# A change to a kernel

A Trainium2 kernel in raw Bass. Each change is traced through the code before it is run; then its result is given, and at the end why.

## The inputs

From the reference program:

~~~python
D_MODEL = 1024
BATCH = 1
SEQ = 2048
DEPTH = 1
CHUNK = 64
HEAD_DIM = 64
SB_WIDTH = D_MODEL // 2
N_SB_HEADS = SB_WIDTH // HEAD_DIM
POOL_WINDOWS = (2, 4, 8, 16)
N_POOL_GROUPS = len(POOL_WINDOWS)
POOL_WIDTH = D_MODEL // 2
POOL_GROUP_DIM = POOL_WIDTH // N_POOL_GROUPS
N_BRANCHES = 2
MIX_PROJ_WIDTH = 3 * SB_WIDTH + POOL_WIDTH + N_BRANCHES * D_MODEL
Q_BLOCK = 128
N_EXPERT_GROUPS = 4
EXPERTS_PER_GROUP = 8
N_EXPERTS = N_EXPERT_GROUPS * EXPERTS_PER_GROUP
TOP_K_INNER = 2
D_EXPERT = D_MODEL // 2
MOE_BLOCK = 256
N_MOD = 6
EPS = 1e-6
kernel_name = 'hybrid_stickbreak_pool_hmoe_block'
_drawn_inputs = setup_inputs
def setup_inputs(seed: int = 0) -> dict:
    key = jax.random.key(seed)
    ks = jax.random.split(key, 20)
    f32 = jnp.float32
    def nrm(k, shape, scale):
        return jax.random.normal(k, shape, f32) * scale
    L = DEPTH
    return {
        'x': nrm(ks[0], (BATCH, SEQ, D_MODEL), 1.0),
        'c': nrm(ks[1], (BATCH, D_MODEL), 1.0),
        'norm1_g': 1.0 + nrm(ks[2], (L, D_MODEL), 0.05),
        'norm2_g': 1.0 + nrm(ks[3], (L, D_MODEL), 0.05),
        'w_ada': nrm(ks[4], (L, D_MODEL, N_MOD * D_MODEL), 0.5 * D_MODEL ** -0.5),
        'b_ada': nrm(ks[5], (L, N_MOD * D_MODEL), 0.01),
        'w_in': nrm(ks[6], (L, D_MODEL, MIX_PROJ_WIDTH), D_MODEL ** -0.5),
        'pool_w': nrm(ks[7], (L, N_POOL_GROUPS, POOL_GROUP_DIM, POOL_GROUP_DIM), POOL_GROUP_DIM ** -0.5),
        'pool_scale': 1.0 + nrm(ks[8], (L, POOL_WIDTH), 0.1),
        'w_branch_sb': nrm(ks[9], (L, SB_WIDTH, D_MODEL), SB_WIDTH ** -0.5),
        'w_branch_pool': nrm(ks[10], (L, POOL_WIDTH, D_MODEL), POOL_WIDTH ** -0.5),
        'w_out': nrm(ks[11], (L, D_MODEL, D_MODEL), D_MODEL ** -0.5),
        'w_route_group': nrm(ks[12], (L, D_MODEL, N_EXPERT_GROUPS), D_MODEL ** -0.5),
        'b_route_group': nrm(ks[13], (L, N_EXPERT_GROUPS), 0.01),
        'w_route_expert': nrm(ks[14], (L, N_EXPERT_GROUPS, D_MODEL, EXPERTS_PER_GROUP), D_MODEL ** -0.5),
        'b_route_expert': nrm(ks[15], (L, N_EXPERT_GROUPS, EXPERTS_PER_GROUP), 0.01),
        'w_exp_gate': nrm(ks[16], (L, N_EXPERTS, D_MODEL, D_EXPERT), D_MODEL ** -0.5),
        'w_exp_up': nrm(ks[17], (L, N_EXPERTS, D_MODEL, D_EXPERT), D_MODEL ** -0.5),
        'w_exp_down': nrm(ks[18], (L, N_EXPERTS, D_EXPERT, D_MODEL), D_EXPERT ** -0.5),
        'norm_f_g': 1.0 + nrm(ks[19], (D_MODEL,), 0.05),
    }
def setup_inputs(seed=0):
    import zlib
    import numpy as np
    out = dict(_drawn_inputs(seed))
    spreads = {}
    factors = {'norm1_g': 4.256,
     'norm2_g': 3.151,
     'b_ada': 4.518,
     'pool_scale': 3.355,
     'b_route_group': 8.0,
     'b_route_expert': 8.0}
    for name, (base, spread) in spreads.items():
        noise = np.random.default_rng([zlib.crc32(name.encode()), seed]).standard_normal(out[name].shape)
        drawn = base * np.exp(spread * noise) if base else spread * noise
        out[name] = __import__('jax').numpy.asarray(drawn.astype(out[name].dtype))
    for name, factor in factors.items():
        out[name] = (out[name] * factor).astype(out[name].dtype)
    return out
~~~

## The kernel

This version passes the check below. Parts that the changes do not touch are left out, as marked.

~~~python
from contextlib import ExitStack
import concourse.bass as bass
from concourse import mybir
ALU = mybir.AluOpType
ACT = mybir.ActivationFunctionType
AX_X = mybir.AxisListType.X
F32 = mybir.dt.float32
I32 = mybir.dt.int32
U32 = mybir.dt.uint32
F32R = mybir.dt.float32r
ds = bass.ds
P = 128
SEQ, D = 2048, 1024
KD = D // P
TILES = SEQ // P
BANK = 512
HD = 64
SBW = D // 2
PAIRS = SBW // P
POOLW = D // 2
GROUPS = 4
# ... lines 22 to 24 left out
EG, EPG = 4, 8
NE = EG * EPG
F = D // 2
KF = F // P
BLOCKS = 2 * SEQ // P + NE
K_OFF, V_OFF, P_OFF, GS_OFF, GP_OFF = SBW, 2 * SBW, 3 * SBW, 3 * SBW + POOLW, 3 * SBW + POOLW + D
class Scope:
# ... lines 32 to 34 left out
    def sb(self, name, shape, dt=F32):
        return self.stack.enter_context(self.nc.sbuf_tensor(f"{self.tag}_{name}", shape, dt))
    def ps(self, name, shape, dt=F32):
        return self.stack.enter_context(self.nc.psum_tensor(f"{self.tag}_{name}", shape, dt))
    def sem(self, name):
        handle = self.stack.enter_context(self.nc.semaphore(f"{self.tag}_{name}"))
        self.numbers.append(handle.num)
        return handle
    def sems(self, name, n):
        return [self.sem(f"{name}{k}") for k in range(n)]
# ... lines 45 to 52 left out
def constants_phase(nc, const):
    with ExitStack() as stack:
        s = Scope(nc, stack, "cst")
        filled, cut, ints, floats = s.sem("filled"), s.sem("cut"), s.sem("ints"), s.sem("floats")
# ... lines 57 to 59 left out
        def _(pool):
            pool.memset(const["ident"][:], 0.0).then_inc(filled, 1)
            pool.memset(const["before"][:], 1.0).then_inc(filled, 1)
            pool.memset(const["ones"][:], 1.0).then_inc(filled, 1)
# ... lines 64 to 70 left out
            pool.affine_select(out=const["causal"][:, 0:P], in_=const["causal"][:, 0:P],
                               compare_op=ALU.is_gt, fill=1.0, base=0, pattern=[[1, P]],
                               channel_multiplier=-1).then_inc(cut, 1)
            pool.iota(iota_i[:], [[1, P]], base=0, channel_multiplier=0).then_inc(ints, 1)
            pool.iota(const["rows"][:], [[P, TILES]], base=0, channel_multiplier=1).then_inc(ints, 1)
            pool.wait_ge(ints, 2)
# ... lines 77 to 149 stand in the diff
        PARTS = ("high", "low")
        x, h = s.sb("x", [P, 2, D]), s.sb("h", [P, 2, D])
        junk = s.sb("junk", [P, D])
        ssq, rms, rstd = s.sb("ssq", [P, 2]), s.sb("rms", [P, 2]), s.sb("rstd", [P, 2])
        raw = s.sb("raw", [P, 2, KD, P])
        w = [s.sb(f"w_{part}", [P, GROUPS, KD, P], F32R) for part in PARTS]
        w2, p_scale = s.sb("w2", [P, GROUPS, P]), s.sb("p_scale", [P, GROUPS])
        piece = [s.sb(f"piece_{part}", [P, RING, BANK], F32R) for part in PARTS]
        pT = s.sb("pT", [P, 2, GROUPS, L])
        sums, mean, inv = s.sb("sums", [P, 2, L]), s.sb("mean", [P, 2, BANK]), s.sb("inv", [P, PAD])
        opT = s.sb("opT", [P, 2, BANK])
        turned = s.ps("turned", [P, KD * P])
        proj, mapped = s.ps("proj", [P, GROUPS, BANK]), s.ps("mapped", [P, 2, BANK])
        x_loaded, raw_loaded, small_loaded, stored = s.sems("x_loaded", 2), s.sems("raw_loaded", 2), s.sem("small_loaded"), s.sems("stored", 2)
        ssq_done, rms_done, rstd_done, scaled, h_done = (s.sem("ssq_done"), s.sem("rms_done"), s.sem("rstd_done"),
                                                         s.sem("scaled"), s.sem("h_done"))
        turn_done, hT_done, w_high, w_low = s.sem("turn_done"), s.sem("hT_done"), s.sem("w_high"), s.sem("w_low")
        piece_high, piece_low, piece_used = s.sem("piece_high"), s.sem("piece_low"), s.sem("piece_used")
        pT_done, filled, sums_done, mean_done = s.sem("pT_done"), s.sem("filled"), s.sem("sums_done"), s.sem("mean_done")
# ... lines 169 to 175 stand in the diff
                    if project_first and 0 <= i - 1 < CHUNKS:
                        project(i - 1, q)
                    if i < CHUNKS and norm:
                        norm(i * TC + q)
                    if not project_first and 0 <= i - 1 < CHUNKS and project:
                        project(i - 1, q)
                    if 0 <= i - 2 < CHUNKS and pool:
                        pool(i - 2, q)
                if 0 <= i - 1 < CHUNKS and project_end:
                    project_end(i - 1)
                if 0 <= i - 2 < CHUNKS and pool_end:
                    pool_end(i - 2)
        def behind(work):
            return {"pool": lambda i, q: work(i, q - 2) if q >= 2 else None,
                    "pool_end": lambda i: [work(i, g) for g in (GROUPS - 2, GROUPS - 1)]}
        def tokens(i):
            c = CHUNKS - 1 - i
            return slice(c * BANK, (c + 1) * BANK)
        @block.sync
        def _(sp):
            def load_x(n):
                if n >= 2:
                    sp.wait_ge(scaled, n - 1)
                t = TILES - 1 - n
                sp.dma_start(x[:, n % 2], ins["x"][0, t * P:(t + 1) * P, :]).then_inc(x_loaded[n % 2], 16)
                if n < GROUPS:
                    if n >= 2:
                        sp.wait_ge(w_low, n - 1)
                    sp.dma_start(raw[:, n % 2], w_in[:, :, P_OFF + n * P:P_OFF + (n + 1) * P]).then_inc(raw_loaded[n % 2], 16)
                if n == GROUPS:
# ... lines 206 to 218 stand in the diff
        def _(pe):
            def turn(n):
                pe.wait_ge(h_done, n + 1)
                if n:
                    pe.wait_ge(hT_done, n)
                for k in range(KD):
                    mm = pe.transpose(turned[:, k * P:(k + 1) * P], h[:, n % 2, k * P:(k + 1) * P], const["ident"][:])
                mm.then_inc(turn_done, 1)
            def project(i, q):
                if i == 0 and q == 0:
                    pe.wait_ge(w_low, GROUPS)
                if i and q == 0:
                    pe.wait_ge(pT_done, i * (GROUPS + 1) - 1)
                for k in (2 * q, 2 * q + 1):
                    n = i * KD + k
                    pe.wait_ge(piece_low, n + 1)
                    for g in range(GROUPS):
                        for a, b in ((0, 0), (0, 1), (1, 0)):
                            mm = pe.matmul(proj[:, g], w[a][:, g, k], piece[b][:, n % RING],
                                           start=(k == 0 and a + b == 0), stop=(k == KD - 1 and a == 1))
                    mm.then_inc(piece_used, 1)
# ... lines 240 to 245 stand in the diff
                    pe.wait_ge(small_loaded, 32)
                pe.wait_ge(mean_done, n + 1)
                if n >= 2:
                    pe.wait_ge(opT_done, n - 1)
                pe.matmul(mapped[:, n % 2], w2[:, g], mean[:, n % 2], start=True, stop=True).then_inc(map_done, 1)
            schedule(norm=turn, project=project, pool=pool, pool_end=lambda i: map_group(i, GROUPS - 1))
        @block.scalar
        def _(act):
            def square(n):
# ... lines 255 to 259 left out
                act.activation(rms[:, n % 2:n % 2 + 1], ssq[:, n % 2:n % 2 + 1], ACT.Sqrt, bias=const["eps"][:],
                               scale=1.0 / D).then_inc(rms_done, 1)
            def norm(n):
                if n + 1 < TILES:
                    square(n + 1)
                if n < GROUPS:
                    act.wait_ge(raw_loaded[n % 2], 16 * (n // 2 + 1))
                    act.copy(w[0][:, n], raw[:, n % 2]).then_inc(w_high, 1)
                t = TILES - 1 - n
                act.wait_ge(turn_done, n + 1)
                act.copy(hT[:, :, t * P:(t + 1) * P], turned[:].rearrange("p (k t) -> p k t", k=KD)).then_inc(hT_done, 1)
            def project(i, q):
                act.wait_ge(hT_done, (i + 1) * TC)
                for k in (2 * q, 2 * q + 1):
                    n = i * KD + k
                    if n >= RING:
                        act.wait_ge(piece_used, n - RING + 1)
                    act.copy(piece[0][:, n % RING], hT[:, k, tokens(i)]).then_inc(piece_high, 1)
            def take(i):
                act.wait_ge(piece_used, (i + 1) * KD)
                if i >= 2:
                    act.wait_ge(mean_done, (i - 1) * GROUPS)
                for g in range(GROUPS):
                    act.copy(pT[:, i % 2, g, 0:BANK], proj[:, g]).then_inc(pT_done, 1)
                if i:
                    act.wait_ge(pT_done, i * (GROUPS + 1) - 1)
                    act.copy(pT[:, i % 2, :, BANK:L], pT[:, 1 - i % 2, :, 0:PAD]).then_inc(pT_done, 1)
            def finish(i, g):
                n = i * GROUPS + g
                if n == 0:
                    act.wait_ge(small_loaded, 32)
                if n >= 2:
# ... lines 292 to 305 stand in the diff
            def chained(ins_):
                nonlocal done
                done += 1
                ins_.then_inc(sums_done, 1)
                dve.wait_ge(sums_done, done)
            def low(out, source, high, sem):
                dve.tensor_tensor(out, source, high.bitcast(F32), ALU.subtract).then_inc(sem, 1)
            def norm(n):
                u = n % 2
                dve.wait_ge(rms_done, n + 1)
                dve.reciprocal(rstd[:, u:u + 1], rms[:, u:u + 1]).then_inc(rstd_done, 1)
                dve.wait_ge(rstd_done, n + 1)
                if n >= 2:
                    dve.wait_ge(turn_done, n - 1)
# ... lines 320 to 328 stand in the diff
            def project(i, q):
                for k in (2 * q, 2 * q + 1):
                    n = i * KD + k
                    dve.wait_ge(piece_high, n + 1)
                    low(piece[1][:, n % RING], hT[:, k, tokens(i)], piece[0][:, n % RING], piece_low)
            def means(i, g):
                n = i * GROUPS + g
                width = WINDOWS[g]
                if n == 0:
                    dve.wait_ge(filled, 1 + PAD)
                if g == 0:
                    dve.wait_ge(pT_done, (i + 1) * (GROUPS + 1) - 1)
                if n:
                    dve.wait_ge(mean_done, n)
                p = pT[:, i % 2, g]
                src, length = p, L
                for level in range(g + 1):
                    out = sums[:, level % 2]
                    length -= 1 << level
                    chained(dve.tensor_tensor(out[:, 0:length], src[:, 0:length], src[:, 1 << level:length + (1 << level)], ALU.add))
                    src = out
                if n >= 2:
                    dve.wait_ge(map_done, n - 1)
                m = mean[:, n % 2]
                whole = BANK - (width - 1 if i == 0 else 0)
                op = dve.scalar_tensor_tensor(m[:, 0:whole], src[:, 0:whole], 1.0 / width, p[:, 0:whole], ALU.mult, ALU.subtract)
                if i == 0:
                    chained(op)
                    chained(dve.tensor_tensor(m[:, whole:BANK], src[:, whole:BANK], inv[:, PAD - (width - 1):PAD], ALU.mult))
# ... lines 358 to 364 stand in the diff
    RING = 3
    steps = []
    for q in range(TILES):
        for k in range(q, TILES, CHUNK):
            steps.append((q, k, min(CHUNK, TILES - k), k == q, k + CHUNK >= TILES))
    N = len(steps)
    PIECES = CHUNKS * KD
    last_step = {q: n for n, (q, _, _, _, last) in enumerate(steps) if last}
    PIECES_AT = (24, 27, 30)
    with ExitStack() as stack:
        s = Scope(nc, stack, "att")
        PARTS = ("high", "low")
        raw = s.sb("raw", [P, KD, P])
        w = [s.sb(f"w_{part}", [P, 3, KD, P], F32R) for part in PARTS]
        piece = [s.sb(f"piece_{part}", [P, RING, BANK], F32R) for part in PARTS]
# ... lines 380 to 389 left out
        z = s.ps("z", [P, 4, BANK])
        turned = s.ps("turned", [P, 2, BANK])
        acc = s.ps("acc", [P, 2, BANK])
        banks = ((z[:, 0], z[:, 1], z[:, 2]), (z[:, 3], turned[:, 0], turned[:, 1]))
# ... lines 394 to 399 left out
        o_done, o_stored = s.sem("o_done"), s.sems("o_stored", 2)
        w_in = ins["w_in"][0].rearrange("(k p) n -> p k n", p=P)
        block = stack.enter_context(nc.Block())
        def at(g, n, h):
            return g * (2 * N) + (2 * n + h + 1)
# ... lines 405 to 408 left out
        def _(pool):
            with pool.Fori(1, PAIRS) as g:
                for j, off in enumerate((0, K_OFF, V_OFF)):
                    pool.wait_ge(w_low, g * 3 + j)
                    pool.dma_start(raw[:], w_in[:, :, ds(g * P + off, P)]).then_inc(w_loaded, 16)
                    pool.wait_ge(w_loaded, g * 48 + (16 * (j + 1) - 48))
                    pool.wait_ge(piece_used, g * PIECES + RING)
# ... lines 416 to 420 left out
        def _(pe):
            pe.sem_inc(piece_used, RING)
            pe.wait_ge(v_pad, 1)
            with pe.Fori(0, PAIRS) as g:
                pe.wait_ge(w_low, g * 3 + 3)
                def turn_dv(c):
                    pe.wait_ge(dvT_done, g * CHUNKS + (c + 1))
                    if c >= 2:
                        pe.wait_ge(dv_done, g * CHUNKS + (c - 1))
                    for t in range(CHUNK):
                        mm = pe.transpose(acc[:, c % 2, t * P:(t + 1) * P], dvT[:, c % 2, t * P:(t + 1) * P], const["ident"][:])
                    mm.then_inc(dv_turned, 1)
                for c in range(CHUNKS):
                    if c >= 2:
                        pe.wait_ge(high_done, g * (7 * CHUNKS) + 7 * (c - 1))
                        pe.wait_ge(low_done, g * (4 * CHUNKS) + 4 * (c - 1))
                    for k in range(KD):
                        n = c * KD + k
                        pe.wait_ge(piece_low, g * PIECES + (n + 1))
                        for j in range(3):
                            for a, b in ((0, 0), (0, 1), (1, 0)):
                                mm = pe.matmul(banks[c % 2][j], w[a][:, j, k], piece[b][:, n % RING],
                                               start=(k == 0 and a + b == 0), stop=(k == KD - 1 and a == 1))
                        mm.then_inc(piece_used, 1)
# ... lines 445 to 448 left out
                pe.wait_ge(high_done, g * (7 * CHUNKS) + 7 * (CHUNKS - 1))
                pe.wait_ge(low_done, g * (4 * CHUNKS) + 4 * (CHUNKS - 1))
                def scores(n):
                    q, k, m, _, _ = steps[n]
                    for h in range(2):
                        if n >= 2:
                            pe.wait_ge(stay_done, at(g, n - 2, h))
# ... lines 456 to 458 left out
                def turn(n):
                    m = steps[n][2]
                    for h in range(2):
                        pe.wait_ge(prod_done, at(g, n, h))
                        if n >= 1:
                            pe.wait_ge(prodT_done, at(g, n - 1, h))
                        for b in range(m):
                            mm = pe.transpose(turned[:, h, b * P:(b + 1) * P], prod[:, h, n % 2, b * P:(b + 1) * P],
                                              const["ident"][:])
                        mm.then_inc(turn_done, 1)
                def weigh(n):
                    q, k, m, first, last = steps[n]
                    for h in range(2):
                        if first and q:
                            pe.wait_ge(o_done, g * TILES + (q + 1))
                        pe.wait_ge(prodT_done, at(g, n, h))
                        if first:
                            pe.matmul(acc[:, h, 0:HD], vT[side(h), q * P:q * P + 1].to_broadcast([HD, P]),
                                      const["ident"][side(h), side(h)], start=True, stop=False)
                        for b in range(m):
                            mm = pe.matmul(acc[:, h, 0:HD], prodT[n % 2][h][:, b * P:(b + 1) * P],
                                           dv[:, k + b, h * HD:(h + 1) * HD], start=False, stop=(last and b == m - 1))
                        mm.then_inc(pv_done, 1)
                scores(0)
                pe.wait_ge(high_done, g * (7 * CHUNKS) + 7 * CHUNKS)
                pe.wait_ge(low_done, g * (4 * CHUNKS) + 4 * CHUNKS)
                turn_dv(CHUNKS - 2)
                turn_dv(CHUNKS - 1)
                pe.wait_ge(dv_done, g * CHUNKS + CHUNKS)
                for n in range(N):
                    if n + 1 < N:
# ... lines 490 to 493 left out
                weigh(N - 1)
# ... lines 495 to 503 left out
        def _(act):
            def split_piece(g, n):
                act.wait_ge(piece_used, g * PIECES + (n + 1))
                act.copy(piece[0][:, n % RING], columns(n)).then_inc(piece_high, 1)
            def take(g, c):
                tokens = slice(c * BANK, (c + 1) * BANK)
                act.wait_ge(piece_used, g * PIECES + (RING + KD * (c + 1)))
                q_bank, k_bank, v_bank = banks[c % 2]
                for h in range(2):
                    act.copy(q_sides[h][side(h), tokens], q_bank[side(h)]).then_inc(high_done, 1)
                for h in range(2):
                    act.copy(k_twice[h][side(h), tokens], k_bank[side(h)]).then_inc(high_done, 1)
                for h in range(2):
                    act.copy(k_twice[h][side(h, other=True), tokens], k_bank[side(h)]).then_inc(high_done, 1)
                act.copy(vT[:, tokens], v_bank).then_inc(high_done, 1)
                if c >= 2:
                    copy_dv(g, c - 2)
            def copy_dv(g, c):
                act.wait_ge(dv_turned, g * CHUNKS + (c + 1))
                act.copy(dv[:, c * CHUNK:(c + 1) * CHUNK].rearrange("p t n -> p (t n)"), acc[:, c % 2]).then_inc(dv_done, 1)
# ... lines 524 to 531 left out
            with act.Fori(0, PAIRS) as g:
                projections(act, g, split_piece, take)
                def stays(n):
                    m = steps[n][2]
                    for h in range(2):
# ... lines 537 to 539 left out
                        act.activation(stay[:, h, n % 2, 0:m * P], z[:, 2 * (n % 2) + h, 0:m * P], ACT.Sigmoid,
                                       scale=-HD ** -0.5).then_inc(stay_done, 1)
# ... lines 542 to 557 left out
        def _(dve):
# ... lines 559 to 563 left out
            def take(g, c):
                tokens = slice(c * BANK, (c + 1) * BANK)
# ... lines 566 to 628 left out
def branches_phase(nc, ins, const, hT, o_dram, opT_dram, mT_dram):
    NB, TB, KS = SEQ // BANK, BANK // P, SBW // P
    UNITS = 2 * KD
    with ExitStack() as stack:
        s = Scope(nc, stack, "mix")
        PARTS = ("high", "low")
# ... lines 635 to 640 left out
        opT = [s.sb(f"opT_{part}", [P, KS, BANK], F32R) for part in PARTS]
        gate, part = s.sb("gate", [P, 2, BANK]), s.sb("part", [P, 2, BANK])
        mT = s.sb("mT", [P, BANK])
        gate_ps, branch_ps, turned = s.ps("gate_ps", [P, 2, BANK]), s.ps("branch_ps", [P, 2, BANK]), s.ps("turned", [P, 2, BANK])
        w_loaded, o_loaded, op_loaded, stored = s.sems("w_loaded", 2), s.sems("o_loaded", 2), s.sems("op_loaded", 2), s.sem("stored")
# ... lines 646 to 672 left out
        def _(pe):
            def product(to, w, x, blocks, before=None):
                for k in range(blocks):
# ... lines 676 to 679 left out
                    mm = pe.matmul(to, w[1][:, k], x[0][:, k], start=False, stop=(k == blocks - 1))
# ... lines 681 to 696 left out
            def turn(b):
                for t in range(TB):
# ... lines 699 to 701 left out
                    for k in range(KS):
                        mm = pe.transpose(turned[:, t % 2, k * P:(k + 1) * P], o[:, t % 2, k * P:(k + 1) * P], const["ident"][:])
# ... lines 704 to 710 left out
        def all_units(eng, split_hT, start, unit, split, finish, hT_before):
            def tokens(b, more):
                start(b)
                with eng.Fori(0, KD - 1) as d:
                    for j in range(2):
                        unit(b, d, j)
                        split(b * UNITS + 2 * d + (j + 2), j, b * KD + d + 1)
                    finish(b, d)
                unit(b, KD - 1, 0)
                if not hT_before:
                    unit(b, KD - 1, 1)
                if more:
                    split_hT(b + 1)
                    split(b * UNITS + UNITS, 0, b * KD + KD)
                if hT_before:
                    unit(b, KD - 1, 1)
                if more:
                    split(b * UNITS + (UNITS + 1), 1, b * KD + KD)
                finish(b, KD - 1)
# ... lines 730 to 736 left out
        def _(act):
# ... lines 738 to 759 left out
            def finish(b, d):
                act.wait_ge(mT_done, b * KD + d + 2)
                act.dma_start(mT_dram[ds(d * P, P) if not isinstance(d, int) else slice(d * P, (d + 1) * P), ds(b * BANK, BANK)],
                              mT[:]).then_inc(stored, 16)
# ... lines 764 to 808 left out
def output_phase(nc, ins, const, mod2, logits, mT_dram, x2_dram, h2_dram):
    with ExitStack() as stack:
        s = Scope(nc, stack, "out")
        PARTS = ("high", "low")
# ... lines 813 to 817 left out
        hT = [s.sb(f"hT{u}", [P, KD, P]) for u in range(2)]
# ... lines 819 to 823 left out
        turned = s.ps("turned", [P, KD * P])
        routed = s.ps("routed", [P, 2, BANK])
        w_loaded, m_loaded, x_loaded, wr_loaded = s.sems("w_loaded", 2), s.sems("m_loaded", 2), s.sems("x_loaded", 2), s.sem("wr_loaded")
# ... lines 827 to 830 left out
        normed, turn_done, hT_done, route_done, logits_done = (s.sem("normed"), s.sem("turn_done"), s.sem("hT_done"),
                                                               s.sem("route_done"), s.sem("logits_done"))
        gate1, shift, scale = mod2[:, 0:D], mod2[:, D:2 * D], mod2[:, 2 * D:3 * D]
# ... lines 834 to 838 left out
            def load(i, u):
                pool.wait_ge(m_low, 2 * i + (u + 1))
                pool.dma_start(raw_m[:, u], merged[:, :, ds(i * (2 * P) + u * P, P)]).then_inc(m_loaded[u], 16)
                pool.wait_ge(normed, 2 * i + (u + 1))
                pool.wait_ge(x2_stored[u], i * 16 + 16)
                pool.dma_start(x[:, u], ins["x"][0, ds(i * (2 * P) + u * P, P), :]).then_inc(x_loaded[u], 16)
# ... lines 845 to 959 left out
            def add(i, u):
                dve.wait_ge(proj_done, 2 * i + (u + 3))
                dve.wait_ge(x2_done, 2 * i + (u + 1))
                dve.tensor_tensor(scaled_out[:], proj[:, u], gate1, ALU.mult).then_inc(gate_done, 1)
                dve.wait_ge(gate_done, 2 * i + (u + 3))
                dve.wait_ge(x_loaded[u], i * 16 + 16)
                dve.tensor_tensor(x[:, u], x[:, u], scaled_out[:], ALU.add).then_inc(x2_done, 1)
# ... lines 967 to 1015 left out
def dispatch_phase(nc, const, logits, weight, slot, tables):
    T = TILES
    with ExitStack() as stack:
# ... lines 1019 to 1041 left out
        at = {}
        count = [0]
# ... lines 1044 to 1137 left out
        def _(pe):
# ... lines 1139 to 1142 left out
            for j in range(2):
                pe.wait_ge(done, at[f"hot{j}"])
                for t in range(T):
                    mm = pe.matmul(slot_rows[:, 0:BLOCKS + 1], place_hot[:, j, t], block_hot[:, j, t],
                                   start=(j == 0 and t == 0), stop=(j == 1 and t == T - 1))
            mm.then_inc(rows_found, 1)
def experts_phase(nc, ins, const, gate2, tables, h2_dram, y_dram):
# ... lines 1150 to 1154 left out
    with ExitStack() as stack:
# ... lines 1156 to 1160 left out
        hT = [[s.sb(f"hT{u}_{part}", [P, KD, P], F32R) for part in ("high", "low")] for u in range(2)]
# ... lines 1162 to 1166 left out
        turned = s.ps("turned", [P, KD * P])
# ... lines 1168 to 1170 left out
        h_loaded, stored = s.sems("h_loaded", 2), s.sems("stored", 2)
        raw_loaded, high_done, low_done = s.sems("raw_loaded", PIECES), s.sems("high_done", PIECES), s.sems("low_done", PIECES)
        turn_done, hT_high, hT_low = s.sem("turn_done"), s.sem("hT_high"), s.sem("hT_low")
        gate_done, up_done, sig_done = s.sem("gate_done"), s.sem("up_done"), s.sem("sig_done")
        gated_done, act_done, turn2_done = s.sem("gated_done"), s.sem("act_done"), s.sem("turn2_done")
# ... lines 1176 to 1198 left out
        def _(sp):
            def load(n, pieces):
                with sp.If(is_new(sp, n)):
                    e = sp.value_load(tables["expert"][0:1, ds(n, 1)], min_val=0, max_val=NE - 1)
                    o = ordinal(sp, n)
                    for c in pieces:
                        sp.wait_ge(low_done[c], o)
                        sp.dma_start(raw[:, c], source[c][ds(e, 1), :, (c % 2) * HALF:(c % 2 + 1) * HALF].rearrange(
                            "e p n -> (e p) n")).then_inc(raw_loaded[c], 16)
# ... lines 1208 to 1252 left out
        def _(pe):
            def product(out, x, pieces, cols):
                k_half = HALF // cols
                for c in range(cols // BANK):
                    for k in range(2 * k_half):
                        at = (k % k_half) * cols + c * BANK
# ... lines 1259 to 1263 left out
                        mm = pe.matmul(to, x[1][:, k], w_high, start=False, stop=(k == 2 * k_half - 1))
# ... lines 1265 to 1268 left out
            def turn(n, u, i):
                pe.wait_ge(h_loaded[u], 16 * i + 16)
                pe.wait_ge(hT_low, n + 1)
                for k in range(KD):
                    mm = pe.transpose(turned[:, k * P:(k + 1) * P], h[u][:].rearrange("p (c k) -> p k c", k=KD)[:, k],
                                      const["ident"][:])
                mm.then_inc(turn_done, 1)
            def turn_hidden(n):
                pe.wait_ge(act_done, n + 2)
                pe.wait_ge(act_hT_low, n + 1)
                for k in range(KF):
                    mm = pe.transpose(turned2[:, k * P:(k + 1) * P], act_h[:].rearrange("p (f k) -> p k f", k=KF)[:, k],
# ... lines 1281 to 1311 left out
        def _(act):
# ... lines 1313 to 1338 left out
            def store(n, u):
                act.wait_ge(y_done, n + 2)
                act.dma_start(y_dram[ds(n * P, P), :], y[:, u]).then_inc(stored[u], 16)
            def work(n, u, i, first, last):
# ... lines 1343 to 1347 left out
                act.activation(sig[:], gate[:], ACT.Sigmoid).then_inc(sig_done, 1)
# ... lines 1349 to 1353 left out
            for u in range(2):
                act.sem_inc(stored[u], 16)
# ... lines 1356 to 1362 left out
            for u in range(2):
                act.wait_ge(stored[u], 16 * more + 32)
            act.nop(nofuse=True)
        @block.vector
        def _(dve):
# ... lines 1368 to 1375 left out
            def copy_hT(n, u):
                dve.wait_ge(hT_high, n + 1)
                dve.tensor_tensor(hT[u][1][:].rearrange("p k t -> p (k t)"), turned[:],
                                  hT[u][0][:].rearrange("p k t -> p (k t)").bitcast(F32), ALU.subtract).then_inc(hT_low, 1)
# ... lines 1380 to 1383 left out
            def take(n, u, i):
                dve.wait_ge(down_done, n + 3)
                dve.wait_ge(stored[u], 16 * i + 16)
                dve.tensor_tensor(y[:, u], down[:], gate2[:], ALU.mult).then_inc(y_done, 1)
            def work(n, u, i, first, last):
# ... lines 1389 to 1391 left out
                dve.wait_ge(sig_done, n + 1)
                dve.tensor_tensor(gated[:], sig[:], gate[:], ALU.mult).then_inc(gated_done, 1)
# ... lines 1394 to 1400 left out
                dve.tensor_tensor(act_h[:], gated[:], up[:], ALU.mult).then_inc(act_done, 1)
                if not last:
                    split_piece(n + 1, UP[:1])
                if not first:
                    take(n - 1, 1 - u, i - 1 + u)
            dve.memset(zero[:], 0.0).then_inc(zero_set, 1)
            for c in GATE + UP[:1] + DOWN[:1]:
                dve.sem_inc(low_done[c], 1)
            dve.sem_inc(hT_low, 1)
            dve.sem_inc(gated_done, 1)
            dve.sem_inc(act_done, 1)
            dve.sem_inc(act_hT_low, 1)
            dve.sem_inc(y_done, 1)
# ... lines 1414 to 1419 left out
            take(2 * more + 1, 1, more)
def final_phase(nc, ins, const, weight, slot, x2_dram, y_dram, out):
    with ExitStack() as stack:
        s = Scope(nc, stack, "fin")
        B = 3
# ... lines 1425 to 1429 left out
        x_loaded, y_loaded, g_loaded, stored = s.sems("x_loaded", B), s.sems("y_loaded", B), s.sem("g_loaded"), s.sems("stored", B)
# ... lines 1431 to 1434 left out
        def _(pool):
            for t in range(TILES):
                if t >= B:
                    pool.wait_ge(x3_done, t - B + 1)
                for j, y in enumerate((ya, yb)):
                    pool.indirect_dma_start(y[t % B][:], None, y_dram,
                                            bass.IndirectOffsetOnAxis(ap=slot[:, j, t:t + 1], axis=0)).then_inc(y_loaded[t % B], 16)
        @block.sync
        def _(sp):
            sp.dma_start(g[:], ins["norm_f_g"].unsqueeze(0).partition_broadcast(P)).then_inc(g_loaded, 16)
            for t in range(TILES):
                if t >= B:
                    sp.wait_ge(res_done, t - B + 1)
                    sp.dma_start(out[0, (t - B) * P:(t - B + 1) * P, :], res[:, t % B]).then_inc(stored[t % B], 16)
                sp.dma_start(x[:, t % B], x2_dram[t * P:(t + 1) * P, :]).then_inc(x_loaded[t % B], 16)
            for t in range(TILES - B, TILES):
                sp.wait_ge(res_done, t + 1)
                sp.dma_start(out[0, t * P:(t + 1) * P, :], res[:, t % B]).then_inc(stored[t % B], 16)
            for u in range(B):
                sp.wait_ge(stored[u], 16 * len(range(u, TILES, B)))
        @block.scalar
        def _(act):
# ... lines 1457 to 1460 left out
            for t in range(TILES):
# ... lines 1462 to 1466 left out
                act.activation(rms[:, t:t + 1], ssq[:, t:t + 1], ACT.Sqrt, bias=const["eps"][:],
                               scale=1.0 / D).then_inc(rms_done, 1)
        @block.vector
        def _(dve):
            def combine(t):
                u = t % B
                dve.wait_ge(first_done, t + 1)
                dve.scalar_tensor_tensor(yb[u][:], yb[u][:], weight[:, 1, t:t + 1], ya[u][:], ALU.mult, ALU.add).then_inc(sum_done, 1)
                dve.wait_ge(sum_done, t + 1)
                dve.wait_ge(x_loaded[u], 16 * (t // B + 1))
                dve.tensor_tensor(x[:, u], x[:, u], yb[u][:], ALU.add).then_inc(x3_done, 1)
            def normalise(t):
# ... lines 1479 to 1482 left out
                if t >= B:
                    dve.wait_ge(stored[u], 16 * (t // B))
                dve.scalar_tensor_tensor(res[:, u], x[:, u], rstd[:, t:t + 1], g[:], ALU.mult, ALU.mult).then_inc(res_done, 1)
            dve.wait_ge(g_loaded, 16)
# ... lines 1487 to 1491 left out
def hybrid_layer_kernel(nc, ins, out):
    Scope.numbers = []
    o_dram = nc.dram_tensor("o_rows", [SEQ, SBW], F32, kind="Internal").ap()
    opT_dram = nc.dram_tensor("opT_rows", [POOLW, SEQ], F32, kind="Internal").ap()
# ... lines 1496 to 1499 left out
    with ExitStack() as stack:
        s = Scope(nc, stack, "all")
        const = {
            "ident": s.sb("ident", [P, P]),
            "before": s.sb("before", [P, P]), "ones": s.sb("ones", [P, P]), "causal": s.sb("causal", [P, BANK]),
            "eps": s.sb("eps", [P, 1]), "iota": s.sb("iota", [P, P]), "rows": s.sb("rows", [P, TILES], U32),
        }
# ... lines 1507 to 1520 stand in the diff
            output_phase(nc, ins, const, mod2, logits, mT_dram, x2_dram, h2_dram)
        tables = {name: s.sb(f"block_{name}", [P, n], I32)
                  for name, n in (("expert", BLOCKS + 1), ("new", BLOCKS + 1), ("ordinal", BLOCKS + 1), ("blocks", 2))}
        tables["rows"] = s.sb("slot_rows", [P, BLOCKS + 1], U32)
        dispatch_phase(nc, const, logits, weight, slot, tables)
        experts_phase(nc, ins, const, gate2, tables, h2_dram, y_dram)
        final_phase(nc, ins, const, weight, slot, x2_dram, y_dram, out)
_INS = ["x", "c", "norm1_g", "norm2_g", "w_ada", "b_ada", "w_in", "pool_w", "pool_scale", "w_branch_sb",
# ... lines 1529 to 1535 left out
    arrays, ins = {}, {}
# ... lines 1537 to 1542 left out
        ins[name] = nc.dram_tensor(f"in_{name}", a.shape, mybir.dt.from_np(a.dtype), kind="ExternalInput").ap()
# ... lines 1544 to 1547 left out
~~~

## The check

Each version is built for the chip and then run in the instruction-level simulator with its race detector on. The run must end, and the outputs must be finite and agree with the reference within bounds. A version can fail by a data race, a semaphore race, a deadlock, NaN or inf, wrong values, a read of memory that it has not written, or a refusal by the build. The simulator fills memory that was never written with NaN and refuses most reads of bytes that still belong to an earlier tile.

## Change 1, to the kernel above

~~~diff
--- before.py
+++ after.py
@@ -77,73 +77,60 @@
             pool.tensor_copy(const["iota"][:], iota_i[:]).then_inc(floats, 1)
             pool.wait_ge(cut, 3)
             pool.wait_ge(floats, 1)
-def modulation_phase(nc, ins, mod1, mod2, gate2):
-    SLOTS_W, N = 3, 6 * D // BANK
+def modulation_phase(nc, ins, const, mod1, c_act):
+    N = 2 * D // BANK
     with ExitStack() as stack:
         s = Scope(nc, stack, "ada")
-        w = s.sb("w", [P, SLOTS_W, KD, BANK])
-        c_col, c_sig, c_act = s.sb("c_col", [P, KD]), s.sb("c_sig", [P, KD]), s.sb("c_act", [P, KD])
+        w = s.sb("w", [P, N, KD, BANK])
+        c_col, c_sig = s.sb("c_col", [P, KD]), s.sb("c_sig", [P, KD])
         c_wide = s.sb("c_wide", [P, KD, P])
-        ones = s.sb("ones", [P, P])
-        g = s.sb("g", [P, 2, D])
-        out = s.ps("out", [P, SLOTS_W, BANK])
-        w_loaded = s.sems("w_loaded", SLOTS_W)
+        g = s.sb("g", [P, D])
+        out = s.ps("out", [P, N, BANK])
+        w_loaded = s.sems("w_loaded", N)
         c_loaded, b_loaded, g_loaded = s.sem("c_loaded"), s.sem("b_loaded"), s.sem("g_loaded")
-        ones_set, sig_done, act_done, wide_done = s.sem("ones_set"), s.sem("sig_done"), s.sem("act_done"), s.sem("wide_done")
-        product_done, added = s.sem("product_done"), s.sem("added")
+        sig_done, act_done, wide_done = s.sem("sig_done"), s.sem("act_done"), s.sem("wide_done")
+        product_done, added, scaled = s.sem("product_done"), s.sem("added"), s.sem("scaled")
         w_ada = ins["w_ada"][0].rearrange("(p k) n -> p k n", k=KD)
         block = stack.enter_context(nc.Block())
         @block.sync
         def _(sp):
-            sp.dma_start(c_col[:], ins["c"][0].rearrange("(p k) -> p k", k=KD)).then_inc(c_loaded, 16)
+            for n in range(N):
+                sp.dma_start(w[:, n], w_ada[:, :, n * BANK:(n + 1) * BANK]).then_inc(w_loaded[n], 16)
             sp.dma_start(mod1[:], ins["b_ada"][0:1, 0:2 * D].partition_broadcast(P)).then_inc(b_loaded, 16)
-            sp.dma_start(mod2[:], ins["b_ada"][0:1, 2 * D:5 * D].partition_broadcast(P)).then_inc(b_loaded, 16)
-            sp.dma_start(gate2[:], ins["b_ada"][0:1, 5 * D:].partition_broadcast(P)).then_inc(b_loaded, 16)
-            with sp.Fori(0, N // SLOTS_W) as i:
-                for u in range(SLOTS_W):
-                    sp.wait_ge(product_done, i * SLOTS_W + u + 1)
-                    sp.dma_start(w[:, u], w_ada[:, :, ds(i * (SLOTS_W * BANK) + u * BANK, BANK)]).then_inc(w_loaded[u], 16)
+            sp.dma_start(g[:], ins["norm1_g"][0:1].partition_broadcast(P)).then_inc(g_loaded, 16)
         @block.scalar
         def _(act):
-            act.dma_start(g[:, 0], ins["norm1_g"][0:1].partition_broadcast(P)).then_inc(g_loaded, 16)
-            act.dma_start(g[:, 1], ins["norm2_g"][0:1].partition_broadcast(P)).then_inc(g_loaded, 16)
+            act.dma_start(c_col[:], ins["c"][0].rearrange("(p k) -> p k", k=KD)).then_inc(c_loaded, 16)
             act.wait_ge(c_loaded, 16)
             act.activation(c_sig[:], c_col[:], ACT.Sigmoid).then_inc(sig_done, 1)
         @block.tensor
         def _(pe):
-            pe.sem_inc(product_done, SLOTS_W)
             pe.wait_ge(wide_done, KD)
-            with pe.Fori(0, N // SLOTS_W) as i:
-                for u in range(SLOTS_W):
-                    pe.wait_ge(w_loaded[u], i * 16 + 16)
-                    pe.wait_ge(added, i * SLOTS_W + u + 1)
-                    for k in range(KD):
-                        mm = pe.matmul(out[:, u], c_wide[:, k], w[:, u, k], start=(k == 0), stop=(k == KD - 1))
-                    mm.then_inc(product_done, 1)
+            for n in range(N):
+                pe.wait_ge(w_loaded[n], 16)
+                for k in range(KD):
+                    mm = pe.matmul(out[:, n], c_wide[:, k], w[:, n, k], start=(k == 0), stop=(k == KD - 1))
+                mm.then_inc(product_done, 1)
         @block.vector
         def _(dve):
-            dve.sem_inc(added, SLOTS_W)
-            dve.memset(ones[:], 1.0).then_inc(ones_set, 1)
             dve.wait_ge(sig_done, 1)
             dve.tensor_tensor(c_act[:], c_col[:], c_sig[:], ALU.mult).then_inc(act_done, 1)
-            dve.wait_ge(ones_set, 1)
             dve.wait_ge(act_done, 1)
             for k in range(KD):
-                dve.tensor_scalar(c_wide[:, k], ones[:], c_act[:, k:k + 1], None, ALU.mult).then_inc(wide_done, 1)
-            dve.wait_ge(b_loaded, 48)
+                dve.tensor_scalar(c_wide[:, k], const["ones"][:], c_act[:, k:k + 1], None, ALU.mult).then_inc(wide_done, 1)
+            dve.wait_ge(b_loaded, 16)
             for n in range(N):
-                dve.wait_ge(product_done, SLOTS_W + n + 1)
-                out_row, at = (mod1, 0) if n * BANK < 2 * D else (mod2, 2 * D) if n * BANK < 5 * D else (gate2, 5 * D)
-                part = out_row[:, n * BANK - at:(n + 1) * BANK - at]
-                dve.tensor_tensor(part, part, out[:, n % SLOTS_W], ALU.add).then_inc(added, 1)
-            dve.wait_ge(added, SLOTS_W + N)
-            dve.wait_ge(g_loaded, 32)
-            for j, scale in enumerate((mod1[:, D:2 * D], mod2[:, 2 * D:3 * D])):
-                dve.scalar_tensor_tensor(scale, scale, 1.0, g[:, j], ALU.add, ALU.mult).then_inc(act_done, 1)
-            dve.wait_ge(act_done, 3)
-def front_phase(nc, ins, const, mod1, hT, opT_dram):
+                dve.wait_ge(product_done, n + 1)
+                part = mod1[:, n * BANK:(n + 1) * BANK]
+                dve.tensor_tensor(part, part, out[:, n], ALU.add).then_inc(added, 1)
+            dve.wait_ge(added, N)
+            dve.wait_ge(g_loaded, 16)
+            scale = mod1[:, D:2 * D]
+            dve.scalar_tensor_tensor(scale, scale, 1.0, g[:], ALU.add, ALU.mult).then_inc(scaled, 1)
+            dve.wait_ge(scaled, 1)
+def front_phase(nc, ins, const, mod1, c_act, mod2, gate2, hT, opT_dram):
     CHUNKS, TC = SEQ // BANK, BANK // P
-    RING = 4
+    RING = 3
     L = BANK + PAD
     with ExitStack() as stack:
         s = Scope(nc, stack, "fr")
@@ -169,7 +156,17 @@
         map_done, opT_done = s.sem("map_done"), s.sem("opT_done")
         shift, scale = mod1[:, 0:D], mod1[:, D:2 * D]
         w_in = ins["w_in"][0].rearrange("(k p) n -> p k n", p=P)
+        ADA = 2 * D // TILES
+        ada = s.sb("ada", [P, 2, KD, ADA])
+        g2 = x[:, 0]
+        ada_loaded, g2_loaded, bias_loaded, zeroed = s.sems("ada_loaded", 2), s.sem("g2_loaded"), s.sem("bias_loaded"), s.sem("zeroed")
+        DVE_STEPS, POOL_STEPS = KD, 5
+        mac_dve, mac_pool = s.sem("mac_dve"), s.sem("mac_pool")
+        mod_summed, mod_done, scale2_done = s.sem("mod_summed"), s.sem("mod_done"), s.sem("scale2_done")
+        w_ada = ins["w_ada"][0].rearrange("(p k) n -> p k n", k=KD)
         block = stack.enter_context(nc.Block())
+        def rest(at, n):
+            return mod2[:, at:at + n] if at < 3 * D else gate2[:, at - 3 * D:at - 3 * D + n]
         def schedule(norm=None, project=None, pool=None, project_end=None, pool_end=None, project_first=False):
             for i in range(CHUNKS + 2):
                 for q in range(TC):
@@ -206,13 +203,31 @@
                     sp.dma_start(w2[:], ins["pool_w"][0].rearrange("g c n -> c g n")).then_inc(small_loaded, 16)
                     sp.dma_start(p_scale[:], ins["pool_scale"][0].rearrange("(g p) -> p g", p=P),
                                  allow_slow_non_contiguous=True).then_inc(small_loaded, 16)
+            def load_ada(n):
+                for u, (summed, count) in enumerate(((mac_dve, DVE_STEPS), (mac_pool, POOL_STEPS))):
+                    if n:
+                        sp.wait_ge(summed, n * count)
+                    at = 2 * D + (2 * n + u) * ADA
+                    sp.dma_start(ada[:, u], w_ada[:, :, at:at + ADA]).then_inc(ada_loaded[u], 16)
+                if n == 0:
+                    sp.wait_ge(zeroed, 2)
+                    sp.dma_start(mod2[0:1], ins["b_ada"][0:1, 2 * D:5 * D]).then_inc(bias_loaded, 16)
+                    sp.dma_start(gate2[0:1], ins["b_ada"][0:1, 5 * D:]).then_inc(bias_loaded, 16)
             def store(i, g):
                 n = i * GROUPS + g
                 sp.wait_ge(opT_done, n + 1)
                 sp.dma_start(opT_dram[g * P:(g + 1) * P, tokens(i)], opT[:, n % 2]).then_inc(stored[n % 2], 16)
             load_x(0)
             load_x(1)
-            schedule(norm=lambda n: load_x(n + 2) if n + 2 < TILES else None, **behind(store))
+            load_ada(0)
+            def load(n):
+                if n + 2 < TILES:
+                    load_x(n + 2)
+                if n + 1 < TILES:
+                    load_ada(n + 1)
+            schedule(norm=load, **behind(store))
+            sp.wait_ge(scaled, TILES)
+            sp.dma_start(g2, ins["norm2_g"][0:1].partition_broadcast(P)).then_inc(g2_loaded, 16)
             for u in range(2):
                 sp.wait_ge(stored[u], 8 * CHUNKS * GROUPS)
         @block.tensor
@@ -240,6 +255,16 @@
             def pool(i, q):
                 if q:
                     map_group(i, q - 1)
+                if i == CHUNKS - 1:
+                    for n in (2 * q, 2 * q + 1):
+                        if n == 0:
+                            pe.wait_ge(mac_dve, TILES * DVE_STEPS)
+                            pe.wait_ge(mac_pool, TILES * POOL_STEPS)
+                            pe.wait_ge(hT_done, TILES)
+                        if n >= 2:
+                            pe.wait_ge(mod_done, n - 1)
+                        pe.matmul(turned[:, (n % 2) * BANK:(n % 2 + 1) * BANK], const["ones"][:], rest(n * BANK, BANK),
+                                  start=True, stop=True).then_inc(mod_summed, 1)
             def map_group(i, g):
                 n = i * GROUPS + g
                 if n == 0:
@@ -292,14 +317,40 @@
                     act.wait_ge(stored[n % 2], 16 * (n // 2))
                 act.wait_ge(map_done, n + 1)
                 act.mul(opT[:, n % 2], mapped[:, n % 2], p_scale[:, g:g + 1]).then_inc(opT_done, 1)
+            def follow(i, q):
+                if q >= 2:
+                    finish(i, q - 2)
+                if i == CHUNKS - 1:
+                    for n in (2 * q, 2 * q + 1):
+                        act.wait_ge(mod_summed, n + 1)
+                        act.copy(rest(n * BANK, BANK), turned[:, (n % 2) * BANK:(n % 2 + 1) * BANK]).then_inc(mod_done, 1)
             square(0)
-            schedule(norm=norm, project=project, project_end=take, project_first=True, **behind(finish))
+            schedule(norm=norm, project=project, project_end=take, project_first=True, pool=follow,
+                     pool_end=behind(finish)["pool_end"])
             act.wait_ge(hT_done, TILES)
         @block.gpsimd
         def _(pool):
+            pool.memset(mod2[:], 0.0).then_inc(zeroed, 1)
+            pool.memset(gate2[:], 0.0).then_inc(zeroed, 1)
             pool.memset(pT[:, 0, :, BANK:L], 0.0).then_inc(filled, 1)
             for j in range(PAD):
                 pool.memset(inv[:, j:j + 1], 1.0 / (PAD - j)).then_inc(filled, 1)
+            pool.wait_ge(bias_loaded, 32)
+            steps = 0
+            def add(out, a, b, op=ALU.add):
+                nonlocal steps
+                steps += 1
+                pool.tensor_tensor(out, a, b, op).then_inc(mac_pool, 1)
+                pool.wait_ge(mac_pool, steps)
+            for n in range(TILES):
+                pool.wait_ge(ada_loaded[1], 16 * (n + 1))
+                slot, half = ada[:, 1], KD // 2
+                add(slot, slot, c_act[:].unsqueeze(2).to_broadcast([P, KD, ADA]), ALU.mult)
+                while half:
+                    add(slot[:, 0:half], slot[:, 0:half], slot[:, half:2 * half])
+                    half //= 2
+                part = rest((2 * n + 1) * ADA, ADA)
+                add(part, part, slot[:, 0])
         @block.vector
         def _(dve):
             done = 0
@@ -320,9 +371,18 @@
                 dve.scalar_tensor_tensor(h[:, u], x[:, u], rstd[:, u:u + 1], scale, ALU.mult, ALU.mult).then_inc(scaled, 1)
                 dve.wait_ge(scaled, n + 1)
                 dve.tensor_tensor(h[:, u], h[:, u], shift, ALU.add).then_inc(h_done, 1)
+            def sum_rows(n):
+                dve.wait_ge(ada_loaded[0], 16 * (n + 1))
+                part = rest(2 * n * ADA, ADA)
+                for k in range(KD):
+                    if k:
+                        dve.wait_ge(mac_dve, KD * n + k)
+                    dve.scalar_tensor_tensor(part, ada[:, 0, k], c_act[:, k:k + 1], part, ALU.mult, ALU.add).then_inc(mac_dve, 1)
             def norm_ahead(n):
                 if n + 1 < TILES:
                     norm(n + 1)
+                if n:
+                    sum_rows(n - 1)
                 if n < GROUPS:
                     dve.wait_ge(w_high, n + 1)
                     low(w[1][:, n], raw[:, n % 2], w[0][:, n], w_low)
@@ -358,7 +418,14 @@
                     op = dve.tensor_tensor(m[:, whole:BANK], m[:, whole:BANK], p[:, whole:BANK], ALU.subtract)
                 op.then_inc(mean_done, 1)
             norm(0)
-            schedule(norm=norm_ahead, project=project, pool=means, project_first=True)
+            dve.wait_ge(bias_loaded, 32)
+            schedule(norm=norm_ahead, project=project, pool=lambda i, q: (means(i, q), sum_rows(TILES - 1) if (i, q) == (CHUNKS - 2, 0) else None),
+                     project_first=True)
+            dve.wait_ge(g2_loaded, 16)
+            dve.wait_ge(mod_done, 3 * D // BANK)
+            scale2 = mod2[:, 2 * D:3 * D]
+            dve.scalar_tensor_tensor(scale2, scale2, 1.0, g2, ALU.add, ALU.mult).then_inc(scale2_done, 1)
+            dve.wait_ge(scale2_done, 1)
 def attention_phase(nc, ins, const, hT, o_dram, w_loaded):
     CHUNK = BANK // P
     CHUNKS = SEQ // BANK
@@ -1507,14 +1574,15 @@
         gate2 = s.sb("gate2", [P, D])
         w_loaded = s.sem("w_loaded")
         Scope.numbers = []
+        c_act = s.sb("c_act", [P, KD])
         logits = s.sb("logits", [P, TILES, EG + NE])
         weight, slot = s.sb("weight", [P, 2, TILES]), s.sb("slot", [P, 2, TILES], U32)
         constants_phase(nc, const)
         with nc.sbuf_tensor("mod2", [P, 3 * D], F32) as mod2:
             with nc.sbuf_tensor("hT", [P, KD, SEQ], F32) as hT:
                 with nc.sbuf_tensor("mod1", [P, 2 * D], F32) as mod1:
-                    modulation_phase(nc, ins, mod1, mod2, gate2)
-                    front_phase(nc, ins, const, mod1, hT, opT_dram)
+                    modulation_phase(nc, ins, const, mod1, c_act)
+                    front_phase(nc, ins, const, mod1, c_act, mod2, gate2, hT, opT_dram)
                 attention_phase(nc, ins, const, hT, o_dram, w_loaded)
                 clear_phase(nc)
                 branches_phase(nc, ins, const, hT, o_dram, opT_dram, mT_dram)
~~~

### Trace

**Step 1. The diff, in order.**
- `modulation_phase`: computes only `mod1` (N=4). `w` becomes [P,4,KD,BANK], `out` takes 4 PSUM banks, `c_act` is now the caller's, and `const["ones"]` replaces a local tile. `scaled` is new, and the `Fori` priming is gone.
- `front_phase`: RING goes from 4 to 3. It adds `ada` [P,2,8,128], `g2 = x[:, 0]`, `rest`, and new semaphores.
- SP: `load_ada(n)` waits on `mac_dve` and `mac_pool`, bias rows go to partition 0, `load` replaces the lambda, and `g2` is loaded at the end.
- PE: eight ones-matmuls into the two banks of `turned` in the last chunk.
- ACT: `follow` copies those sums back.
- GpSimd: zeroes `mod2` and `gate2`, then multiplies and folds the odd slices.
- DVE: `sum_rows` handles the even slices, and the scale is finished at the end.
- Caller: `c_act` is allocated and the arguments change.

**Step 2. Modulation.** Each `w[:, n]` is loaded once, and PE waits `w_loaded[n]` at 16. Each `out[:, n]` is written once, so the removed `added` wait guarded a reuse that no longer exists. `out` needs 4 banks of 8. DVE reads `c_col` after `sig_done`, which follows `c_loaded`. It reads `const["ones"]`, which `constants_phase` fills. The `added` wait of 4 and `g_loaded` 16 precede the scale. This part closes.

**Step 3. Space in the front phase, in bytes.** Outer tiles: hT 65536, mod1 8192, mod2 12288, gate2 4096, const about 4164, c_act 32, logits 2304, weight and slot 256, giving 96868. Front tiles, taking PAD as 15 from the largest window (its line is omitted): x 8192, h 8192, junk 4096, statistics 24, raw 8192, w 32768, w2 2048, p_scale 16, piece 12288, pT 16864, sums 4216, mean 4096, inv 60, opT 4096, ada 8192, giving 113340. The total is 210208. The Trainium skill's SBUF page gives about 208 KiB usable, so about 2,600 bytes remain. Small padding fits. PSUM: turned 2, proj 4, mapped 2, which is 8 banks as before.

**Step 4. Slices and arithmetic.** ADA = 2048/16 = 128. Thirty-two slices make 4096 columns. `rest` switches at 3072, a multiple of 128 and of 512, so no slice straddles. Row p*8+k of `w_ada` meets `c_act[p,k]`. The bias sits in partition 0 only, so the ones-matmul adds it once to every row. GpSimd takes 1 multiply plus folds at half = 4, 2, 1 plus 1 add, which is 5 steps and matches POOL_STEPS. DVE takes 8. All GpSimd operands are SBUF.

**Step 5. New initial ordering.** Are the zero fills ordered before the bias? SP waits `zeroed` 2. DVE and GpSimd wait `bias_loaded` 32 before accumulating. `load_ada(0)` comes before the schedule and the fills need nothing from SP, so this opening cannot block.

**Step 6. First trip of the ada ring.** SP at step n runs `load_x(n + 2)`, then `load_ada(n + 1)`, which waits `mac_dve >= 8(n+1)`. At n=0 that is 8, from `sum_rows(0)`, which DVE runs in `norm_ahead(1)` after `norm(2)`. `norm(2)` needs x tile 2, already issued by `load_x(2)`, `square(2)` in ACT's `norm(1)`, and `turn_done` 1. ACT's `norm(1)` needs raw tile 1, issued in the prelude. SP gets through. So SP's step n now ends only when DVE has reached step n+1; before, its load depended only on `scaled` and `w_low`. Does anything DVE needs to reach step n+1 sit behind SP's step n load?

**Step 7. SP's stores.** `schedule` calls `norm` before `pool`, so at (i,q) SP runs `load(4i+q)` and then `store(i-2, q-2)` for q>=2. The first chunk step with stores pending and a blocking load is the place to examine.
- (2,2): `load(10)`, then `store(0,0)`.
- (2,3): `load(11)`, then `store(0,1)`.
- End of i=2: `store(0,2)`, `store(0,3)`.

`load(11)` runs `load_x(13)`, needing `scaled` 12, which is met, then `load_ada(12)`, because 12 < 16. That waits `mac_dve >= 12*8 = 96`.

**Step 8. When does mac_dve reach 96?** `sum_rows(11)` supplies increments 89 to 96. It is called from `norm_ahead(12)`, at DVE step (3,0). At (2,3) `norm_ahead(11)` only ran `sum_rows(10)`, leaving 88. DVE uses `project_first=True`, so at (3,0) it runs `project(2,0)` first: n = 16, `dve.wait_ge(piece_high, n + 1)`, that is 17.

**Step 9. Who gives piece_high 17?** ACT's `project(0..1)` give 16. The 17th is ACT's `project(2,0)` at step (3,0). Before it, at the end of i=2, ACT runs `take(1)` and then `pool_end(0)`, which is `finish(0,2)` and `finish(0,3)`.
- `finish(0,2)`: n=2, `stored[0] >= 16`, supplied by `store(0,0)`, already issued at (2,2).
- `finish(0,3)`: n=3, `act.wait_ge(stored[n % 2], 16 * (n // 2))` is `stored[1] >= 16`. Only `store(0,1)` can supply it, as the first DMA on `stored[1]`.

`store(0,1)` is behind `load(11)` on SP.

**Step 10. The cycle, and ways out of it.** SP `load_ada(12)` waits for DVE `sum_rows(11)`. That is behind DVE `project(2,0)`, which waits for ACT `project(2,0)`. That is behind ACT `finish(0,3)`, which waits for SP `store(0,1)`, which is behind SP `load_ada(12)`. Could `follow` have moved the finish calls? It keeps `finish(i, q-2)` for q>=2, and `pool_end` still finishes groups 2 and 3 of the same chunk. Could another engine add to `mac_dve`? Only `sum_rows` does. Could DVE take `sum_rows(11)` earlier? Its only call is in `norm_ahead(12)`; the special call is for tile 15. The cycle is fixed by program order.

**Step 11. Do earlier steps reach it?** At (1,3), SP's `load(7)` waits for `sum_rows(7)` at DVE (2,0), but no pool stage or store exists yet at the end of i=1, so it passes. At (2,0) to (2,2), DVE's next step needs ACT's `finish(0,0)` at most, whose n=0 has no `stored` wait. Those pass. The hang is met at (2,3).

**Step 12. The remaining places.** The ones-matmuls wait for both mac totals and `hT_done` 16 before reusing `turned`. ACT's copies wait `mod_summed`, and bank reuse waits `mod_done`. `g2` overwrites `x[:, 0]` only after `scaled` 16, which implies the earlier squares through `rms_done`. In `sum_rows` each k>0 waits for the preceding accumulation. RING 3 is used consistently through `n - RING + 1`. No earlier race shows in the printed lines.

**Step 13. Weighing.** The arithmetic and buffer reuse hold. The four-engine cycle SP, DVE, ACT, SP (through the store) in `front_phase` depends on no timing and occurs before any output exists. The forecast is a hang.

Verdict before the run: it deadlocks (chance of passing: 4 in 100).

### Result

The version deadlocked.

~~~text
DeadlockException: Deadlock detected!
simulate(): machine quiescent with 48 timeline(s) still parked — deadlock:
  core 0 I-1119: parked on SemWait { wait: SyncWait { sync_type: semaphore, id: 124, ant_name: Some("fr_stored1"), wait_mode: sem_ge_imm, wait_value: Some(16), wait_reg: None }, receive_overhead_ns: 4 }
  core 0 I-1408: parked on SemWait { wait: SyncWait { sync_type: semaphore, id: 144, ant_name: Some("fr_ada_loaded1"), wait_mode: sem_ge_imm, wait_value: Some(208), wait_reg: None }, receive_overhead_ns: 35 }
  core 0 I-1807: parked on SemWait { wait: SyncWait { sync_type: semaphore, id: 134, ant_name: Some("fr_piece_high"), wait_mode: sem_ge_imm, wait_value: Some(17), wait_reg: None }, receive_overhead_ns: 7 }
  core 0 I-266: parked on SemWait { wait: SyncWait { sync_type: semaphore, id: 148, ant_name: Some("fr_mac_dve"), wait_mode: sem_ge_imm, wait_value: Some(96), wait_reg: None }, receive_overhead_ns: 0 }
[cut]
~~~

## Trying a fix

Step 10 found this cycle: `fr_stored1` 16 is ACT's wait, `fr_piece_high` 17 DVE's, `fr_mac_dve` 96 SP's; `fr_ada_loaded1` 208 is GpSimd awaiting `load_ada(12)`. The log is cut. `load_ada(n)` must follow step n-1's stores. Separately, nothing printed waits for `mod_done` 8.

~~~diff
--- before.py
+++ after.py
@@ -224,6 +224,6 @@
                 if n + 2 < TILES:
                     load_x(n + 2)
-                if n + 1 < TILES:
-                    load_ada(n + 1)
+                if n:
+                    load_ada(n)
             schedule(norm=load, **behind(store))
             sp.wait_ge(scaled, TILES)
@@ -423,5 +423,5 @@
                      project_first=True)
             dve.wait_ge(g2_loaded, 16)
-            dve.wait_ge(mod_done, 3 * D // BANK)
+            dve.wait_ge(mod_done, 4 * D // BANK)
             scale2 = mod2[:, 2 * D:3 * D]
             dve.scalar_tensor_tensor(scale2, scale2, 1.0, g2, ALU.add, ALU.mult).then_inc(scale2_done, 1)
~~~

SP step n now waits for `sum_rows(n - 1)` at DVE step n, which needs only x tiles and stores issued by SP in earlier steps; `store(0,1)` precedes `load_ada(12)`. Tiles 0 to 15 are still loaded once, and tile n is used at step n+1. The final DVE wait of 8 equals ACT's eight copies. Space is unchanged. What remains is a race or a value error in the modulation sums that the hang hid. Chance of passing: 85 in 100.

The patched version passed the check.

The run confirms that the cycle is gone; it was not run on a chip. The patch cures it and gives up issuing slice n+1 in step n. Moving `load_ada(12)` behind `store(0,1)` within step 11 would also break this cycle. "Only x tiles and stores" is false: `sum_rows(n - 1)` also waits for `ada_loaded[0]` at 16n, issued a step earlier. No run tested the `mod_done` hunk alone, so its need is unproven.

## Why change 1 failed

The rule comes from the code: each engine's program passes its waits in order, so a blocked load also holds back the stores behind it. In the earlier kernel SP's load lambda called only `load_x`, with no wait on `mac_dve`, so the same stores were reached.

Nothing in the cycle depends on timing, so a chip would hang too (not run).

The trace in hindsight. The forecast of the trace was right, and steps 7 to 10 decided it. Step 13 is false in "four-engine cycle": the cycle joins three engines, SP, DVE and ACT, and its own list names only those. The space total of 210208 bytes recounts correctly, though step 3 assumed PAD as 15 because that line is left out; the patched version building and running settles that doubt of space. The run of the patched version showed no second fault, but that version also had the higher `mod_done` wait, so it does not show that the hang hid none there.

To carry over. When a new blocking wait is put into an engine's program, list what that engine issues after it, and check at every step whether the producer of the awaited count needs any of those, through every engine between. The steps where a first store or a ring reuse comes in are good ones to begin with.
